# Bounds-checked token gather for the MoE blocks: empty slots marked out of range, token numbers shifted by T, and the gather ring cleared first

A Trainium2 kernel in raw Bass, reviewed for correctness before it was run.

## The reference

~~~python
import math
import jax, jax.numpy as jnp
from jax import lax
import numpy as np
D_MODEL = 1024
BATCH = 1
SEQ = 512
DEPTH = 1
N_Q_HEADS = 16
N_KV_HEADS = 2
HEAD_DIM = 64
Q_GROUP = N_Q_HEADS // N_KV_HEADS
WINDOW = 128
BLOCK = 128
ATTN_W = N_Q_HEADS * HEAD_DIM
KV_W = N_KV_HEADS * HEAD_DIM
N_BUCKETS = 32
MAX_DISTANCE = 128
LRU_W = D_MODEL
LRU_BLOCKS = 8
LRU_BW = LRU_W // LRU_BLOCKS
CONV_W = 4
LRU_C = 8.0
N_EXPERTS = 16
N_GROUPS = 4
EXPERTS_PER_GROUP = N_EXPERTS // N_GROUPS
TOP_K = 2
EXPERT_FF = 512
ALPHA = (2 * DEPTH) ** 0.25
BETA = (8 * DEPTH) ** -0.25
LN_EPS = 1e-5
IN_SPLITS = (ATTN_W, KV_W, KV_W, LRU_W, LRU_W, D_MODEL, D_MODEL)
IN_W = sum(IN_SPLITS)
kernel_name = "hybrid_swa_rglru_grouped_moe_deepnorm_adaln"
def _layer_norm(x, g, b):
    xf = x.astype(jnp.float32)
    mu = xf.mean(-1, keepdims=True)
    var = jnp.square(xf - mu).mean(-1, keepdims=True)
    return ((xf - mu) * lax.rsqrt(var + LN_EPS) * g + b).astype(x.dtype)
def _t5_causal_bucket(dist):
    max_exact = N_BUCKETS // 2
    d = np.maximum(dist, 0)
    df = np.maximum(d, 1).astype(np.float32)
    large = max_exact + (np.log(df / max_exact) / math.log(MAX_DISTANCE / max_exact)
                         * (N_BUCKETS - max_exact)).astype(np.int32)
    large = np.minimum(large, N_BUCKETS - 1)
    return np.where(d < max_exact, d, large).astype(np.int32)
def _sliding_window_attention(q, k, v, rel_bias, sink):
    b, s, _ = q.shape
    nb = s // BLOCK
    q = q.reshape(b, nb, BLOCK, N_KV_HEADS, Q_GROUP, HEAD_DIM)
    def band(t):
        t = t.reshape(b, nb, BLOCK, N_KV_HEADS, HEAD_DIM)
        prev = jnp.pad(t[:, :-1], ((0, 0), (1, 0), (0, 0), (0, 0), (0, 0)))
        return jnp.concatenate([prev, t], axis=2)
    kb, vb = band(k), band(v)
    logits = jnp.einsum('bnqkgd,bnskd->bnkgqs', q, kb,
                        preferred_element_type=jnp.float32) * (HEAD_DIM ** -0.5)
    qi = np.arange(BLOCK)[:, None]
    sj = np.arange(2 * BLOCK)[None, :]
    dist = qi + BLOCK - sj
    in_window = (dist >= 0) & (dist < WINDOW)
    key_valid = (np.arange(nb)[:, None] * BLOCK - BLOCK + sj) >= 0
    mask = in_window[None] & key_valid[:, None, :]
    bias = rel_bias.astype(jnp.float32)[_t5_causal_bucket(dist)]
    bias = jnp.transpose(bias, (2, 0, 1)).reshape(N_KV_HEADS, Q_GROUP, BLOCK, 2 * BLOCK)
    logits = jnp.where(mask[None, :, None, None], logits + bias, -jnp.inf)
    sink_l = sink.astype(jnp.float32).reshape(N_KV_HEADS, Q_GROUP, 1, 1)
    m = jnp.maximum(logits.max(-1, keepdims=True), sink_l)
    p = jnp.exp(logits - m)
    probs = p / (p.sum(-1, keepdims=True) + jnp.exp(sink_l - m))
    out = jnp.einsum('bnkgqs,bnskd->bnqkgd', probs.astype(v.dtype), vb)
    return out.reshape(b, s, ATTN_W)
def _rg_lru(xb, conv_w, conv_b, wa, ba, wx, bx, lam):
    b, s, w = xb.shape
    xp = jnp.pad(xb, ((0, 0), (CONV_W - 1, 0), (0, 0)))
    xc = conv_b + sum(conv_w[j] * xp[:, j:j + s] for j in range(CONV_W))
    xh = xc.reshape(b, s, LRU_BLOCKS, LRU_BW)
    r = jax.nn.sigmoid(jnp.einsum('bshi,hij->bshj', xh, wa).reshape(b, s, w) + ba)
    i = jax.nn.sigmoid(jnp.einsum('bshi,hij->bshj', xh, wx).reshape(b, s, w) + bx)
    log_a = -LRU_C * r.astype(jnp.float32) * jax.nn.softplus(-lam.astype(jnp.float32))
    a = jnp.exp(log_a)
    inp = jnp.sqrt(-jnp.expm1(2.0 * log_a)) * (i * xc).astype(jnp.float32)
    def combine(lhs, rhs):
        a1, b1 = lhs
        a2, b2 = rhs
        return a1 * a2, a2 * b1 + b2
    _, h = lax.associative_scan(combine, (a, inp), axis=1)
    return h.astype(xb.dtype)
def _grouped_moe(u, router_w, router_b, w_gate, w_up, w_down):
    b, s, d = u.shape
    t = u.reshape(b * s, d)
    logits = jnp.dot(t, router_w, preferred_element_type=jnp.float32) + router_b.astype(jnp.float32)
    scores = jax.nn.softmax(logits, axis=-1)
    grouped = scores.reshape(-1, N_GROUPS, EXPERTS_PER_GROUP)
    group_score = lax.top_k(grouped, TOP_K)[0].sum(-1)
    g_sel = jnp.argmax(group_score, axis=-1)
    in_group = jnp.take_along_axis(grouped, g_sel[:, None, None], axis=1)[:, 0]
    w_top, i_top = lax.top_k(in_group, TOP_K)
    expert_idx = g_sel[:, None] * EXPERTS_PER_GROUP + i_top
    w_top = w_top / w_top.sum(-1, keepdims=True)
    combine = jnp.sum(jax.nn.one_hot(expert_idx, N_EXPERTS, dtype=jnp.float32)
                      * w_top[..., None], axis=1)
    h = jax.nn.silu(jnp.einsum('td,edf->tef', t, w_gate)) * jnp.einsum('td,edf->tef', t, w_up)
    h = h * combine[..., None].astype(h.dtype)
    out = jnp.einsum('tef,efd->td', h, w_down)
    return out.reshape(b, s, d)
def setup_inputs(seed: int = 0) -> dict:
    key = jax.random.key(seed)
    ks = jax.random.split(key, 24)
    def nrm(k, shape, scale):
        return jax.random.normal(k, shape, jnp.float32) * scale
    x = nrm(ks[0], (BATCH, SEQ, D_MODEL), 1.0)
    c = nrm(ks[1], (BATCH, D_MODEL), 1.0)
    ada_w = nrm(ks[2], (DEPTH, D_MODEL, 6 * D_MODEL), D_MODEL ** -0.5)
    ada_b = nrm(ks[3], (DEPTH, 6 * D_MODEL), 0.02)
    w_in = nrm(ks[4], (DEPTH, D_MODEL, IN_W), D_MODEL ** -0.5)
    v_lo = ATTN_W + KV_W
    w_in = w_in.at[:, :, v_lo:v_lo + KV_W].multiply(BETA)
    attn_sink = nrm(ks[5], (DEPTH, N_Q_HEADS), 0.5)
    rel_bias = nrm(ks[6], (N_BUCKETS, N_Q_HEADS), 0.5)
    conv_w = nrm(ks[7], (DEPTH, CONV_W, LRU_W), CONV_W ** -0.5)
    conv_b = nrm(ks[8], (DEPTH, LRU_W), 0.02)
    lru_wa = nrm(ks[9], (DEPTH, LRU_BLOCKS, LRU_BW, LRU_BW), LRU_BW ** -0.5)
    lru_ba = nrm(ks[10], (DEPTH, LRU_W), 0.02)
    lru_wx = nrm(ks[11], (DEPTH, LRU_BLOCKS, LRU_BW, LRU_BW), LRU_BW ** -0.5)
    lru_bx = nrm(ks[12], (DEPTH, LRU_W), 0.02)
    a_c = jax.random.uniform(ks[13], (DEPTH, LRU_W), jnp.float32, minval=0.9, maxval=0.999)
    a0 = a_c ** (1.0 / LRU_C)
    lru_lambda = jnp.log(a0) - jnp.log1p(-a0)
    w_out = nrm(ks[14], (DEPTH, D_MODEL, D_MODEL), D_MODEL ** -0.5 * BETA)
    ln1_g = 1.0 + nrm(ks[15], (DEPTH, D_MODEL), 0.02)
    ln1_b = nrm(ks[16], (DEPTH, D_MODEL), 0.02)
    router_w = nrm(ks[17], (D_MODEL, N_EXPERTS), D_MODEL ** -0.5)
    router_b = nrm(ks[18], (N_EXPERTS,), 0.01)
    moe_w_gate = nrm(ks[19], (DEPTH, N_EXPERTS, D_MODEL, EXPERT_FF), D_MODEL ** -0.5)
    moe_w_up = nrm(ks[20], (DEPTH, N_EXPERTS, D_MODEL, EXPERT_FF), D_MODEL ** -0.5)
    moe_w_down = nrm(ks[21], (DEPTH, N_EXPERTS, EXPERT_FF, D_MODEL), EXPERT_FF ** -0.5 * BETA)
    ln2_g = 1.0 + nrm(ks[22], (DEPTH, D_MODEL), 0.02)
    ln2_b = nrm(ks[23], (DEPTH, D_MODEL), 0.02)
    return {"x": x, "c": c, "ada_w": ada_w, "ada_b": ada_b, "w_in": w_in,
            "attn_sink": attn_sink, "rel_bias": rel_bias, "conv_w": conv_w, "conv_b": conv_b,
            "lru_wa": lru_wa, "lru_ba": lru_ba, "lru_wx": lru_wx, "lru_bx": lru_bx,
            "lru_lambda": lru_lambda, "w_out": w_out, "ln1_g": ln1_g, "ln1_b": ln1_b,
            "router_w": router_w, "router_b": router_b, "moe_w_gate": moe_w_gate,
            "moe_w_up": moe_w_up, "moe_w_down": moe_w_down, "ln2_g": ln2_g, "ln2_b": ln2_b}
def reference(x, c, ada_w, ada_b, w_in, attn_sink, rel_bias, conv_w, conv_b,
              lru_wa, lru_ba, lru_wx, lru_bx, lru_lambda, w_out, ln1_g, ln1_b,
              router_w, router_b, moe_w_gate, moe_w_up, moe_w_down, ln2_g, ln2_b):
    split_at = np.cumsum(IN_SPLITS)[:-1].tolist()
    c_act = jax.nn.silu(c)
    for l in range(DEPTH):
        mod = (c_act @ ada_w[l] + ada_b[l])[:, None, :]
        shift1, scale1, gate1, shift2, scale2, gate2 = jnp.split(mod, 6, axis=-1)
        u = x * (1.0 + scale1) + shift1
        q, k, v, lru_x, lru_gate, gate_a, gate_b = jnp.split(u @ w_in[l], split_at, axis=-1)
        y_a = _sliding_window_attention(q, k, v, rel_bias, attn_sink[l])
        y_b = _rg_lru(lru_x, conv_w[l], conv_b[l], lru_wa[l], lru_ba[l], lru_wx[l], lru_bx[l],
                      lru_lambda[l]) * jax.nn.gelu(lru_gate)
        y = jax.nn.sigmoid(gate_a) * y_a + jax.nn.sigmoid(gate_b) * y_b
        x = _layer_norm(ALPHA * x + gate1 * (y @ w_out[l]), ln1_g[l], ln1_b[l])
        u = x * (1.0 + scale2) + shift2
        f = _grouped_moe(u, router_w, router_b, moe_w_gate[l], moe_w_up[l], moe_w_down[l])
        x = _layer_norm(ALPHA * x + gate2 * f, ln2_g[l], ln2_b[l])
    return x
_drawn_inputs = setup_inputs
def setup_inputs(seed=0):
    import zlib
    import numpy as np
    out = dict(_drawn_inputs(seed))
    spreads = {}
    factors = {'attn_sink': 21.858,
     'lru_ba': 22.091,
     'lru_bx': 15.055,
     'ln2_g': 22.672,
     'ln2_b': 23.321,
     'router_b': 4.851,
     'rel_bias': 3.096}
    for name, (base, spread) in spreads.items():
        noise = np.random.default_rng([zlib.crc32(name.encode()), seed]).standard_normal(out[name].shape)
        drawn = base * np.exp(spread * noise) if base else spread * noise
        out[name] = __import__('jax').numpy.asarray(drawn.astype(out[name].dtype))
    for name, factor in factors.items():
        out[name] = (out[name] * factor).astype(out[name].dtype)
    return out
~~~

## The kernel before

This version passed the check below.

Parts that the change does not touch are left out, as marked.

~~~python
import math
from contextlib import ExitStack
import numpy as np
import concourse.bass as bass
from concourse import mybir
ALU = mybir.AluOpType
ACT = mybir.ActivationFunctionType
AX = mybir.AxisListType
F32 = mybir.dt.float32
F32R = mybir.dt.float32r
BF16 = mybir.dt.bfloat16
I32 = mybir.dt.int32
U32 = mybir.dt.uint32
P = 128
D = 1024
KT = D // P
T = 512
NT = T // P
NQ, HD = 16, 64
WIN = 128
NBUCKET, MAXDIST = 32, 128
NE, GRP, EPG = 16, 4, 4
FF = 512
FT = FF // P
ALPHA = 2 ** 0.25
EPS = 1e-5
LRU_C = 8.0
MASKED = -1e30
COL_Q, COL_K, COL_V, COL_LX = 0, 1024, 1152, 1280
COL_LG, COL_GA, COL_GB = 2304, 3328, 4352
TILES = ([("k", 0, COL_K), ("v", 0, COL_V)]
         + [("lx", i, COL_LX + P * i) for i in range(KT)]
         + [("q", i, COL_Q + P * i) for i in range(KT)]
         + [("lg", i, COL_LG + P * i) for i in range(KT)]
         + [("gb", i, COL_GB + P * i) for i in range(KT)]
         + [("ga", i, COL_GA + P * i) for i in range(KT)])
NPROJ = len(TILES)
AT = {(kind, i): s for s, (kind, i, _) in enumerate(TILES)}
NSLOT = NPROJ + 1
SPLITS = ([[s + 2] for s in range(39)] + [[41, 42], [43, 44], [45, 46], [47, 48], [49]])
OUT_ORDER = [(t, k) for t in range(2) for k in range(KT)] + [(2, 0), (3, 0), (2, 1), (3, 1)] + [(t, k) for t in (2, 3) for k in range(2, KT)]
NU = 16
START = [13 + (3 * n) // 2 for n in range(NU)]
UNIT_AT = {s: n for n, s in enumerate(START)}
NA2 = 16
A2_BUFS = 3
A2_AT = [3 + (10 * n) // NA2 for n in range(NA2)]
SUB = 32
NOVER = 31
NBLK = NE + NOVER
TCOL = NBLK + 5
ZERO_ROW = (NBLK + 3) * SUB
NSLOTS = 3
ZERO_FROM = list(range(NE, NBLK + 4, 4))
ZERO_AT = 20
C_ID, C_LOW, C_HOT, C_TOK, C_EXP, C_LT, C_GT, C_COLG, C_SEL, C_END = 0, 128, 256, 640, 644, 660, 676, 692, 693, 709
C_IOTA, C_ROW, C_FLIP, C_SEQ = C_END, C_END + 64, C_END + 64 + P, C_END + 64 + 2 * P
FIRST, MORE, LAST, NUM, ORDER = 0, NE, 2 * NE, 3 * NE, 3 * NE + 1
NCTRL = ORDER + NE
NFREE = NE - 3
def constants():
    c = np.zeros((P, C_END + 64 + 3 * P), np.float32)
    c[:, C_ID:C_ID + P] = np.eye(P)
    c[:, C_LOW:C_LOW + P] = np.triu(np.ones((P, P)), 1)
    dist = np.arange(383) - 127
    exact = NBUCKET // 2
    d = np.maximum(dist, 0)
    df = np.maximum(d, 1).astype(np.float32)
    large = exact + (np.log(df / exact) / math.log(MAXDIST / exact) * (NBUCKET - exact)).astype(np.int32)
    bucket = np.where(d < exact, d, np.minimum(large, NBUCKET - 1))
    for j in range(383):
        if 0 <= dist[j] < WIN:
            c[bucket[j], C_HOT + j] = 1.0
        else:
            c[NBUCKET, C_HOT + j] = MASKED
    c[NBUCKET, C_HOT + 383] = MASKED
    c[:, C_TOK:C_TOK + NT] = np.arange(P)[:, None] + P * np.arange(NT)[None]
    c[:, C_EXP:C_EXP + NE] = np.arange(NE)
    i, j = np.arange(4)[:, None], np.arange(4)[None]
    c[:, C_LT:C_LT + 16] = np.where(i < j, 0.0, np.where(i > j, np.finfo(np.float32).tiny, 3e38)).ravel()
    c[:, C_SEL:C_SEL + NE] = np.arange(P)[:, None] % 32 == np.arange(NE)[None]
    c[:, C_COLG] = np.arange(P) // SUB
    c[:, C_IOTA:C_IOTA + 64] = np.arange(64)
    c[:, C_FLIP:C_FLIP + P] = np.eye(P)[::-1]
    c[:, C_SEQ:C_SEQ + P] = np.arange(P)
    c[:, C_ROW:C_ROW + P] = np.arange(P) % SUB
    return c
def hybrid_layer(nc, x, c, ada_w, ada_b, w_in, attn_sink, rel_bias, conv_w, conv_b, lru_wa, lru_ba,
                 lru_wx, lru_bx, lru_lambda, w_out, ln1_g, ln1_b, router_w, router_b, moe_w_gate,
                 moe_w_up, moe_w_down, ln2_g, ln2_b, consts, out):
    def dram(name, shape, dt=F32):
        return nc.dram_tensor(name, shape, dt, kind="Internal").ap()
    bias_vec_d = dram("bias_vec_d", [NQ, 384])
    mod_d = dram("mod_d", [2, 4, 512])
    u2_d = dram("u2_d", [T, D])
    y_d = dram("y_d", [(NBLK + 4) * SUB, D])
    ctx = ExitStack()
    with ctx:
        base = 16512
        top = [base]
        def region(nbytes):
            at = top[0]
            top[0] += nbytes
            assert top[0] <= 229344, top[0]
            return at
        def at(offset, name, shape, dt=F32):
            size = 4 * int(np.prod(shape[1:]))
            assert offset + size <= 229344, name
            return nc.alloc_sbuf_tensor_at(name, shape, dt, offset=offset), offset + size
        KB = 1024
        R_S = region(5 * KB + 768)
        R_A = region(16 * KB)
        R_B = region(16 * KB)
        R_W = region(36 * KB)
        R_Q = region(16 * KB)
        R_U = region(32 * KB)
        R_Y = region(16 * KB)
        R_Z = region(32 * KB)
        R_T = region(38 * KB)
# ... lines 120 to 124 left out
        small.at = R_S
        cst = small("cst", [P, C_END])
        ident = cst[:, C_ID:C_ID + P]
        ones = small("ones", [P, P])
        pcol = small("pcol", [P, 64])
# ... lines 130 to 145 left out
        yrow = small("yrow", [P, 2, NT], U32)
        idn = [small(f"idn{i}", [P, 1], U32) for i in range(2)]
        x_sb, _ = at(R_A, "x_sb", [P, NT, D])
        uT, _ = at(R_B, "uT", [P, KT, T])
# ... lines 150 to 229 left out
        sc = route("sc", [P, NT, NE])
        cge = route("cge", [P, 256])
        cgt = route("cgt", [P, 256])
        rank = route("rank", [P, NT * GRP, EPG])
# ... lines 234 to 258 left out
        at_pos = route("at_pos", [P, 2, NT, P], F32R)
        at_blk = route("at_blk", [P, 2, NT, TCOL], F32R)
        at_w = route("at_w", [P, 2, NT, TCOL])
        wtok = route("wtok", [P, 2, NT])
        assert route.at <= R_A + 16 * KB, route.at - R_A
# ... lines 264 to 270 left out
        o = R_T + 16 * KB
        xring = []
        for i in range(2):
            t_, o = at(o, f"xring{i}", [P, 256])
            xring.append(t_)
        xs, o = at(o, "xs", [P, KT, SUB])
        hsil, o = at(o, "hsil", [P, 256])
        h_sb, o = at(o, "h_sb", [P, FF // 4])
        hT, o = at(o, "hT", [P, FT, SUB])
        ysb = [at(R_W + 32 * KB + KB * i, f"ysb{i}", [P, 256])[0] for i in range(4)]
        gate2c, o = at(o, "gate2c", [P, 256])
        wcol, o = at(o, "wcol", [P, 64])
        g1r, o = at(o, "g1r", [P, D])
        b1r, o = at(o, "b1r", [P, D])
        idx, o = at(o, "idx", [P, TCOL], U32)
        o = (o + 31) // 32 * 32
        ctrl, o = at(o, "ctrl", [P, NCTRL], I32)
        assert o <= R_T + 38 * KB
        o = (o + 31) // 32 * 32
        tokf, o = at(o, "tokf", [P, TCOL])
        o = (o + 31) // 32 * 32
        iota_tok, o = at(o, "iota_tok", [P, P])
        scat = []
        for i in range(NT - 1):
            t_, o = at(o, f"scat{i}", [P, 4, P])
            scat.append(t_)
        assert o <= R_T + 38 * KB
        scat.append(at(R_T + 16 * KB, "scat_last", [P, 4, P])[0])
        g2r, be2r = g1r, b1r
        fsum = small("fsum", [P, NT, 3])
        fin = [[at(home + 4 * KB * i, f"fin{i}{j}", [P, D])[0] for j, home in enumerate((R_B, R_Z, R_Q))]
               for i in range(NT)]
        psum = ctx.enter_context(nc.psum_tensor("psum", [P, 8, 512], F32))
# ... lines 304 to 306 left out
        XB = (1, 2, 3, 5)
# ... lines 308 to 310 left out
        def sem(name):
            return ctx.enter_context(nc.semaphore(name))
# ... lines 313 to 318 left out
        dn_in = [sem(f"dn_in{i}") for i in range(NSLOTS)]
        gath = [sem(f"gath{i}") for i in range(2)]
        iota_in = sem("iota_in")
        bias_dma, bias_in0, bias_in1, flip_in = sem("bias_dma"), sem("bias_in0"), sem("bias_in1"), sem("flip_in")
# ... lines 323 to 330 left out
        names = """setup_done pcol_ps bvec_ps xT_ps u_even u_odd mod1_ps mod1_sb u_hi u_lo split_hi split_lo proj_ps evac
            pcol_sb exp_small dve_order c_done bvec_sb conv_done lr_ps li_ps er_done ti_done
            ix_done ta_done m2_done sqrt_done h_done sc_ps mod1_row logit_done exp_done pt_ps pt_sb o_ps pn_done
            ya_done sq_done g_arg g_tanh gelu_done yb_done y_done y_hi y_lo ada2_used
            mod2_raw mod2_row wout_ps wo_used ln_sqrt_in ln_sqrt x1_done u2_done u2T_ps u2T_sb part_ps part_sb logits_ps
            rt_exp_in rt_exp m_done pos_ps ctrl_done pool_went pe_went y_zero z_done idx_ready onehots idx_ps slotw wcol_ps
            fin_z fin_s fin_sqrt xs_rdy gu_ps silu_done h_done_m
            hT_sb d_ps y_ev fin_n fin_out v_ps v_sb idn_done pool_in t_done a2_done route_done exp_table pr_done pos_made x1_sum x1_mean
            scat_done scat_ps""".split()
        S = {n: sem(n) for n in names}
# ... lines 341 to 356 left out
        def _(sp):
# ... lines 358 to 380 left out
            def load_bias(hg):
                if hg >= 2:
                    sp.wait_ge(S["logit_done"], 4 * (hg - 1))
                for par in range(2):
                    src = bass.AP(bias_vec_d.tensor, (4 * hg + par) * 384, [[1, P], [2 * 384, 2], [1, 256]])
                    sp.dma_start(bias[hg % 2][:, par, :, :], src).then_inc(bias_in[hg % 2], 16)
            sp.wait_ge(S["mod1_ps"], 8)
            sp.dma_start(wax[:, 0, :, :], lru_wa[0].rearrange("h i j -> i h j")).then_inc(lruw_in, 16)
# ... lines 389 to 426 left out
            for m in range(2):
                for half in range(2):
                    sp.wait_ge(S["wo_used"], 2 * m + half + 1)
                    piece(1, 1, m, half)
            for half in range(2):
                sp.wait_ge(S["wo_used"], 5 + half)
                sp.dma_start(wdn[1][:, 2 * half:2 * half + 2, :], wd_v[1][:, half, :, :]).then_inc(dn_in[1], 16)
            sp.wait_ge(S["wo_used"], KT)
            sp.dma_start(iota[:, :], consts[:, C_IOTA:C_IOTA + 64 + P]).then_inc(iota_in, 16)
            for g in range(4):
                sp.dma_start(gate2c[32 * g:32 * g + 32, :],
                             mod_flat[2 * D + 256 * g:2 * D + 256 * g + 256].partition_broadcast(32)).then_inc(ln1_in, 16)
            sp.dma_start(iota_tok[:, :], consts[:, C_SEQ:C_SEQ + P]).then_inc(ln1_in, 16)
            for half in range(2):
                piece(2, 2, 0, half)
# ... lines 442 to 471 left out
            with sp.Fori(1, 5) as trip:
                for slot in range(NSLOTS):
                    e = expert_at(bass.ds(3 * trip + (ORDER + slot), 1))
                    refill(e, slot, last_block(bass.ds(3 * trip + (LAST + slot - 3), 1)))
                e = expert_at(bass.ds(3 * trip + (ORDER + 3), 1))
                last = last_block(bass.ds(3 * trip + LAST, 1))
                sp.wait_ge(S["gu_ps"], last + 1)
                for half in range(2):
# ... lines 480 to 489 left out
        def _(pool):
# ... lines 491 to 493 left out
            pool.dma_start(flip[:, :], consts[:, C_FLIP:C_FLIP + P]).then_inc(flip_in, 16)
            pool.wait_ge(S["proj_ps"], 1)
            for n in range(NA2):
                j, half = n // 2, n % 2
                if n == A2_BUFS:
                    for h in range(2):
                        for g in range(4):
                            lo_ = 2 * D + (4 * h + g) * 512
                            gg = (g + 2 * h) % 4
                            pool.dma_start(adab2[32 * gg:32 * gg + 32, h, :],
                                           ada_b[0, lo_:lo_ + 512].partition_broadcast(32)).then_inc(late_in, 16)
                    for h, v in enumerate((ln1_g, ln1_b)):
                        for g in range(2):
                            pool.dma_start(ln1row[64 + 32 * g:96 + 32 * g, h, :],
                                           v[0, g * 512:(g + 1) * 512].partition_broadcast(32)).then_inc(late_in, 16)
                    pool.dma_start(rw[:, :, 0:NE], router_w.rearrange("(k p) e -> p k e", p=P)).then_inc(late_in, 16)
                    pool.dma_start(rbr[:, :], router_b.rearrange("(a e) -> a e", a=1)).then_inc(late_in, 16)
                if n >= A2_BUFS:
                    pool.wait_ge(S["ada2_used"], n - A2_BUFS + 1)
                pool.dma_start(ada2[n % A2_BUFS][:, :], ada_v[:, j, (2 + 2 * half) * D:(4 + 2 * half) * D])\
                    .then_inc(ada2_sem[n % A2_BUFS], 16)
            pool.wait_ge(S["ada2_used"], NA2)
            pool.memset(zrow[:, :], 0.0).then_inc(S["z_done"], 1)
            pool.wait_ge(S["z_done"], 1)
            pool.wait_ge(mod2_out, 16 * 8)
            for n, first in enumerate(ZERO_FROM):
                pool.wait_ge(S["proj_ps"], ZERO_AT + n)
                blocks_ = min(4, NBLK + 4 - first)
                pool.dma_start(y_d[first * SUB:(first + blocks_) * SUB, :], zrow[0:blocks_ * SUB, :]).then_inc(S["y_zero"], 16)
            pool.wait_ge(S["y_zero"], 16 * len(ZERO_FROM))
            for q in u2_st:
                pool.wait_ge(q, 16)
            pool.wait_ge(S["idx_ready"], 1)
            def gather(par):
                pool.indirect_dma_start(xring[par][:, :], None, u2_g,
                                        bass.IndirectOffsetOnAxis(ap=idn[par][:, 0:1], axis=0)).then_inc(gath[par], 16)
            for par in range(2):
                pool.tensor_copy(idn[par][:, :], idx[:, par:par + 1]).then_inc(S["idn_done"], 1)
                pool.wait_ge(S["idn_done"], par + 1)
                gather(par)
            pool.wait_ge(S["ctrl_done"], 1)
            last = pool.value_load(ctrl[0:1, LAST + NE - 1:LAST + NE], min_val=NE - 1, max_val=NBLK - 1)
            base = (last // 4) * 4
            third_last = pool.value_load(ctrl[0:1, LAST + NE - 3:LAST + NE - 2], min_val=NE - 3, max_val=NBLK - 3)
            def next_gather(b, par):
                pool.wait_ge(S["xs_rdy"], b + 1)
                pool.sem_inc(S["pool_went"], 1)
                pool.tensor_copy(idn[par][:, :], idx[:, bass.ds(b + 2, 1)]).then_inc(S["idn_done"], 1)
                pool.wait_ge(S["idn_done"], b + 3)
                pool.sem_inc(S["pool_went"], 1)
                gather(par)
            with pool.Fori(0, base, 4) as b:
                for j in range(4):
                    next_gather(b + j, j % 2)
            for j in range(2):
                next_gather(base + j, j)
            for q in y_st:
                pool.wait_ge(q, base * 16 + 64)
            pool.sem_inc(S["pool_went"], 1)
            pool.wait_ge(S["gu_ps"], third_last + 1)
            pool.sem_inc(S["pool_went"], 1)
            for t in range(NT):
                for r in range(2):
                    pool.indirect_dma_start(fin[t][1 + r][:, :], None, y_d,
                                            bass.IndirectOffsetOnAxis(ap=yrow[:, r, t:t + 1], axis=0)).then_inc(fgather[t], 16)
        @block.scalar
        def _(act):
            A = act.activation
            act.dma_start(ccol[:, :], c[0].rearrange("(p j) -> p j", j=8)).then_inc(small_in, 16)
            act.dma_start(cst[:, C_ID:C_ID + P], consts[:, C_ID:C_ID + P]).then_inc(id_in, 16)
            act.wait_ge(S["setup_done"], 6)
            for g in range(4):
                act.dma_start(adab1[32 * g:32 * g + 1, :], ada_b[0, g * 512:(g + 1) * 512].rearrange("(a n) -> a n", a=1))\
                    .then_inc(adab_in, 16)
            for j, (a, b) in enumerate(((conv_w[0].rearrange("j (k p) -> (j k) p", p=P), 32),
# ... lines 569 to 573 left out
                act.dma_start(prm[r:r + b, :], a).then_inc(param_in, 16)
            act.dma_start(cst[:, P:C_END], consts[:, P:C_END]).then_inc(const_in, 16)
            act.wait_ge(small_in, 16)
            A(tiny[:, 0, :], ccol[:, :], ACT.Exp, scale=-1.0).then_inc(S["exp_small"], 1)
# ... lines 578 to 612 left out
            def evacuate(s):
# ... lines 614 to 631 left out
                elif kind == "gb":
                    act.wait_ge(S["gelu_done"], min(KT, KT - 1 + i))
                    if i >= 2:
                        act.wait_ge(S["yb_done"], i - 1)
                    A(gt[i % 2][:, :], b, ACT.Tanh, scale=0.5).then_inc(S["evac"], 1)
                else:
                    act.wait_ge(S["yb_done"], min(KT, KT - 1 + i))
                    if i >= 2:
                        act.wait_ge(S["y_done"], i - 1)
# ... lines 641 to 771 left out
            def y_store(b, q):
                act.wait_ge(S["y_ev"], b + 2)
                for g in range(4):
                    act.dma_start(y_v[g, bass.ds(b * SUB, SUB), :], ysb[q][32 * g:32 * g + 32, :]).then_inc(y_st[q], 16)
            for b in range(4):
                gated(b)
# ... lines 778 to 788 left out
            for j in range(1, 4):
                act.wait_ge(S["h_done_m"], base * 2 + 2 * j)
                gated(base + j)
            def moments(t):
# ... lines 793 to 804 left out
        def _(dve):
            V = nc.vector
# ... lines 807 to 881 left out
            for s in range(NPROJ + 2):
# ... lines 883 to 907 left out
                if n is not None:
# ... lines 909 to 920 left out
                    chain(V.scalar_tensor_tensor(negm[:, r, :], mx[:, r, :], -1.0, nsink[:, 4 * hg:4 * hg + 4],
                                                 ALU.mult, ALU.min))
                    V.tensor_tensor(sm[:, r, :], negm[:, r, :], nsink[:, 4 * hg:4 * hg + 4], ALU.subtract)\
                        .then_inc(S["logit_done"], 1)
# ... lines 925 to 993 left out
            for t in range(NT):
# ... lines 995 to 998 left out
                else:
                    dve.wait_ge(S["wo_used"], KT)
                if t >= 1:
                    dve.wait_ge(S["u2_done"], t)
# ... lines 1003 to 1018 left out
                V.scalar_tensor_tensor(u2[t][:, :], zt[:, :], rstd[:, t:t + 1], b2r[:, :], ALU.mult, ALU.add).then_inc(S["u2_done"], 1)
            dve.wait_ge(S["wo_used"], KT)
            mark(V.tensor_copy(low_b[:, :], cst[:, C_LOW:C_LOW + P]))
            mark(V.tensor_copy(ones_b[:, :], ones[:, :]))
            dve.wait_ge(S["logits_ps"], NT)
# ... lines 1024 to 1032 left out
            def ranks(out3, in3, n):
                i_of = in3.unsqueeze(3).to_broadcast([P, n, 4, 4])
                j_of = in3.unsqueeze(2).to_broadcast([P, n, 4, 4])
                ge = cge[:, 0:16 * n].rearrange("p (g i j) -> p g i j", i=4, j=4)
                flat = cge[:, 0:16 * n].rearrange("p (g m) -> p g m", m=16)
                chain(V.tensor_tensor(ge, i_of, j_of, ALU.subtract))
                chain(V.tensor_tensor(flat, flat, cst[:, C_LT:C_LT + 16].unsqueeze(1).to_broadcast([P, n, 16]), ALU.is_ge))
                chain(V.tensor_reduce(out3, cge[:, 0:16 * n].rearrange("p (g i j) -> p g j i", i=4, j=4), AX.X, ALU.add))
            sc3 = sc[:, :, :].rearrange("p t (g e) -> p (t g) e", g=GRP)
            ranks(rank[:, :, :], sc3, 16)
# ... lines 1043 to 1047 left out
            for r in range(2):
                v = r2[:, r, :, :].rearrange("p t (g e) -> p (t g) e", g=GRP)
                k_ = mark(V.scalar_tensor_tensor(v, rank[:, :, :], float(r), gb_, ALU.is_equal, ALU.mult))
            dve.wait_ge(S["dve_order"], k_)
            V.tensor_tensor(mm[:, :, :], r2[:, 0, :, :], r2[:, 1, :, :], ALU.add).then_inc(S["m_done"], 1)
# ... lines 1053 to 1061 left out
            pos = bank[7][:, 0:64].rearrange("p (t e) -> p t e", t=NT)
            mark(V.tensor_scalar(cntq[:, :], bank[7][:, 64:80], 1.0 / SUB, None, ALU.mult))
            chain(V.tensor_tensor(t128[:, :, :, :], r2[:, :, :, :], pos.unsqueeze(1).to_broadcast(two), ALU.mult))
            dve.wait_ge(iota_in, 16)
            over = cge[:, 0:15 * NE].rearrange("p (e m) -> p e m", m=15)
            steps = iota[:, 1:16].unsqueeze(1)
            k_ovc = mark(V.tensor_tensor(over, cntq[:, :].unsqueeze(2).to_broadcast([P, NE, 15]),
# ... lines 1069 to 1072 left out
            dve.wait_ge(S["dve_order"], k_pr)
            k_wb = mark(V.tensor_scalar(prq[:, :, :], pr[:, :, :], 1.0 / SUB, None, ALU.mult))
            ebc = cst[:, C_EXP:C_EXP + NE]
            free = slice(3, NE)
            dve.wait_ge(S["dve_order"], k_ovc)
            k_key = mark(V.scalar_tensor_tensor(key[:, :], ovc[:, :], float(NE), ebc, ALU.mult, ALU.add))
            mark(V.tensor_scalar(blocks[:, :], ovc[:, :], 1.0, None, ALU.add))
            mark(V.tensor_copy(pos_e[:, 0:3], ebc[:, 0:3]))
# ... lines 1081 to 1085 left out
            among = [P, NFREE, NFREE]
            over_f = cge[:, 0:NFREE * NFREE].rearrange("p (e f) -> p e f", f=NFREE)
            k_s = mark(V.tensor_tensor(over_f, key[:, free].unsqueeze(2).to_broadcast(among),
                                       key[:, free].unsqueeze(1).to_broadcast(among), ALU.is_gt))
            dve.wait_ge(S["dve_order"], k_wb)
            k_wb = mark(V.tensor_reduce(wb[:, :, :].rearrange("p r t -> p (r t)"), within, AX.X, ALU.add))
            dve.wait_ge(S["dve_order"], k_s)
            k_s = mark(V.tensor_reduce(smaller[:, free], over_f, AX.X, ALU.add))
            dve.wait_ge(S["dve_order"], k_wb)
            V.scalar_tensor_tensor(pr[:, :, :], wb[:, :, :], -float(SUB), pr[:, :, :], ALU.mult, ALU.add).then_inc(S["pr_done"], 1)
            dve.wait_ge(S["dve_order"], k_s)
            k_d = mark(V.tensor_scalar(down2[:, free], smaller[:, free], -2.0, float(2 * NFREE - 1), ALU.mult, ALU.add))
            mark(V.tensor_scalar(ends[:, free], smaller[:, free], 0.0, float(NFREE), ALU.is_equal, ALU.mult))
            dve.wait_ge(S["dve_order"], k_d)
            chain(V.scalar_tensor_tensor(down2[:, free], smaller[:, free], 2.0, down2[:, free], ALU.mult, ALU.min))
            chain(V.scalar_tensor_tensor(pos_e[:, free], down2[:, free], 2.0, ends[:, free], ALU.add, ALU.add))
            square = [P, NE, NE]
            earlier = cge[:, 0:NE * NE].rearrange("p (e f) -> p e f", f=NE)
            chain(V.tensor_tensor(earlier, pos_e[:, :].unsqueeze(2).to_broadcast(square),
                                  pos_e[:, :].unsqueeze(1).to_broadcast(square), ALU.is_gt))
            chain(V.tensor_tensor(earlier, earlier, blocks[:, :].unsqueeze(1).to_broadcast(square), ALU.mult))
            chain(V.tensor_reduce(first_e[:, :], earlier, AX.X, ALU.add))
            k_fr = of_choice(fr[:, :, :], first_e[:, :].unsqueeze(1).unsqueeze(1).to_broadcast(two))
            dve.wait_ge(S["dve_order"], k_fr)
            chain(V.tensor_tensor(fr[:, :, :], fr[:, :, :], wb[:, :, :], ALU.add))
            for t in range(NT):
                for r in range(2):
                    V.tensor_scalar(at_blk[:, r, t, :], iota[:, 0:TCOL], fr[:, r, t:t + 1], cst[:, C_TOK + t:C_TOK + t + 1],
                                    ALU.is_equal, ALU.mult).then_inc(S["onehots"], 1)
            k_tok = mark(V.tensor_tensor(wtok[:, :, :], wr[:, :, :], wsum[:, :].unsqueeze(1).to_broadcast([P, 2, NT]), ALU.mult))
            dve.wait_ge(S["idx_ps"], 1)
            V.tensor_scalar(idx[:, :], bank[7][:, 128:128 + TCOL], 4.0, cst[:, C_COLG:C_COLG + 1], ALU.mult, ALU.add)\
                .then_inc(S["idx_ready"], 1)
            mark(V.tensor_copy(tokf[:, :], bank[7][:, 128:128 + TCOL]))
            dve.wait_ge(S["dve_order"], k_tok)
            for t in range(NT):
                for r in range(2):
                    V.tensor_scalar(at_w[:, r, t, :], iota[:, 0:TCOL], fr[:, r, t:t + 1], wtok[:, r, t:t + 1],
                                    ALU.is_equal, ALU.mult).then_inc(S["slotw"], 1)
            at_place = cge[:, 0:NE * NE].rearrange("p (q e) -> p q e", e=NE)
            picked = cgt[:, 0:NE * NE].rearrange("p (q e) -> p q e", e=NE)
            chain(V.tensor_tensor(at_place, pos_e[:, :].unsqueeze(1).to_broadcast(square),
                                  ebc.unsqueeze(2).to_broadcast(square), ALU.is_equal))
            def pick(col, of_expert):
                chain(V.tensor_tensor(picked, at_place, of_expert.unsqueeze(1).to_broadcast(square), ALU.mult))
                chain(V.tensor_reduce(ctrlf[:, col:col + NE], picked, AX.X, ALU.add))
            pick(ORDER, ebc)
            pick(MORE, ovc[:, :])
            def x_columns(n, landed):
                dve.wait_ge(gath[n], landed)
                V.transpose(xs[:, :, :].rearrange("p k i -> p (k i)"),
                            xring[n][:, :].rearrange("i (p k) -> i k p", k=KT)).then_inc(S["xs_rdy"], 1)
            x_columns(0, 16)
            pick(FIRST, first_e[:, :])
            chain(V.tensor_tensor(ctrlf[:, LAST:LAST + NE], ctrlf[:, FIRST:FIRST + NE], ctrlf[:, MORE:MORE + NE], ALU.add))
            chain(V.tensor_scalar(ctrlf[:, NUM:NUM + 1], ctrlf[:, LAST + NE - 1:LAST + NE], 1.0, None, ALU.add))
            V.tensor_copy(ctrl[:, :], ctrlf[:, :]).then_inc(S["ctrl_done"], 1)
            chain(V.tensor_scalar(yrf[:, :, :], fr[:, :, :], float(SUB), None, ALU.mult))
            chain(V.tensor_tensor(yrf[:, :, :], yrf[:, :, :], pr[:, :, :], ALU.add))
            last_f = ctrlf[:, LAST + NE - 1:LAST + NE]
            chain(V.tensor_scalar(whole[:, :], iota[:, 1:16], 4.0, last_f, ALU.mult, ALU.is_le))
            chain(V.tensor_reduce(first_late[:, :], whole[:, :], AX.X, ALU.add))
            mark(V.tensor_scalar(yrs[:, :, :], yrf[:, :, :], -float(ZERO_ROW), None, ALU.add))
            chain(V.tensor_scalar(first_late[:, :], first_late[:, :], 4.0 * SUB, None, ALU.mult))
            chain(V.scalar_tensor_tensor(yrs[:, :, :], yrf[:, :, :], first_late[:, 0:1], yrs[:, :, :], ALU.is_lt, ALU.mult))
            V.tensor_scalar(yrow[:, :, :], yrs[:, :, :], float(ZERO_ROW), None, ALU.add).then_inc(S["route_done"], 1)
            dve.wait_ge(S["route_done"], 1)
            dve.wait_ge(S["wcol_ps"], 1)
            chain(V.tensor_copy(wcol[:, 0:TCOL], bank[7][:, 256:256 + TCOL]))
            def next_x_columns(b, par, landed):
                dve.wait_ge(S["gu_ps"], b + 1)
                x_columns(par, landed)
            def gate_times_up(b, again=True):
                dve.wait_ge(S["silu_done"], b + 1)
# ... lines 1160 to 1177 left out
            def y_weighted(b, q, stored):
                dve.wait_ge(S["d_ps"], b + 1)
                dve.wait_ge(y_st[q], stored)
                V.scalar_tensor_tensor(ysb[q][:, :], bank[3][:, 0:256], wcol[:, bass.ds(b, 1)], gate2c[:, :],
                                       ALU.mult, ALU.mult).then_inc(S["y_ev"], 1)
            next_x_columns(0, 1, 16)
            gate_times_up(0, again=False)
            h_columns(0, again=False)
            dve.wait_ge(ln1_in, 16 * 7)
            mark(V.tensor_scalar(rstd[:, :], rstd[:, :], ALPHA, None, ALU.mult))
            chain(V.tensor_scalar(b1r[:, :], b1r[:, :], ALPHA, None, ALU.mult))
            settle(0)
            for b in range(1, NT):
                next_x_columns(b, (b + 1) % 2, 16 * ((b + 1) // 2) + 16)
                gate_times_up(b)
                h_columns(b)
                y_weighted(b - 1, b - 1, 64)
                settle(b)
            last = dve.value_load(ctrl[0:1, LAST + NE - 1:LAST + NE], min_val=NE - 1, max_val=NBLK - 1)
            base = (last // 4) * 4
            with dve.Fori(NT, base, 4) as b:
                for j in range(4):
                    next_x_columns(b + j, (j + 1) % 2, b * 8 + (16 * ((j + 1) // 2) + 16))
                    gate_times_up(b + j)
                    h_columns(b + j)
                    if j == 0:
                        y_weighted(b - 1, 3, b * 16)
                    else:
                        y_weighted(b + (j - 1), j - 1, b * 16 + 64)
            def scatter_rows(q):
                for t in range(NT):
                    V.tensor_scalar(scat[t][:, q, :], iota_tok[:, :], float(P * t), tokf[:, bass.ds(base + q, 1)],
                                    ALU.add, ALU.is_equal).then_inc(S["scat_done"], 1)
            for j in range(4):
                if j < 3:
                    next_x_columns(base + j, (j + 1) % 2, base * 8 + (16 * ((j + 1) // 2) + 16))
                gate_times_up(base + j)
                h_columns(base + j)
                if j == 0:
                    y_weighted(base - 1, 3, base * 16)
                else:
                    y_weighted(base + (j - 1), j - 1, base * 16 + 64)
                if j == 2:
                    dve.wait_ge(S["xs_rdy"], base + 4)
                    scatter_rows(0)
                    scatter_rows(1)
                if j == 3:
                    scatter_rows(2)
                    scatter_rows(3)
            y_weighted(base + 3, 3, base * 16 + 64)
            dve.wait_ge(rows_in, 16 * 5)
            dve.wait_ge(S["x1_done"], NT)
            def by_bank(row):
                return row.rearrange("p (g n) -> p g n", g=4)
            def residual(t):
                z = fin[t][0]
                dve.wait_ge(fgather[t], 32)
                if t < 2:
                    chain(V.tensor_tensor(x1[:, t, :], x1[:, t, :], fin[t][1][:, :], ALU.add))
                dve.wait_ge(S["scat_ps"], t + 1)
                V.tensor_tensor_reduce(by_bank(z[:, :]), by_bank(x1[:, t, :]), late_rows(t), 1.0, 0.0, ALU.add, ALU.add,
                                       fsum[:, t, 0:1]).then_inc(S["fin_z"], 1)
# ... lines 1240 to 1252 left out
        def _(pe):
# ... lines 1254 to 1261 left out
            for j in range(8):
                pe.wait_ge(ada1_sem[j], 16)
                modulate(j, ada1[:, j, :], bank[4], S["mod1_ps"])
                if j == 6:
# ... lines 1266 to 1270 left out
                    pe.wait_ge(const_in, 16)
                    mmul(psum[0:NQ, 6, 0:384], rbs[:, :], cst[0:NBUCKET + 1, C_HOT:C_HOT + 384], start=True, stop=True)\
                        .then_inc(S["bvec_ps"], 1)
            pe.wait_ge(S["mod1_row"], 1)
# ... lines 1275 to 1287 left out
            def project(s):
# ... lines 1289 to 1294 left out
                for k in range(KT):
                    if s == 0:
                        pe.wait_ge(S["u_lo"], k + 1)
                    mmul(bank[s % 2], h[:, k, :], uh[:, k, :], start=(k == 0), stop=False)
                    mmul(bank[s % 2], h[:, k, :], ul[:, k, :], start=False, stop=False)
                    ins = mmul(bank[s % 2], l[:, k, :], uh[:, k, :], start=False, stop=(k == KT - 1))
                ins.then_inc(S["proj_ps"], 1)
            for s in range(NPROJ):
# ... lines 1303 to 1399 left out
            def logits(t):
                pe.wait_ge(S["part_sb"], t + 1)
                o_ = bank[6][:, t * NE:(t + 1) * NE]
                mmul(o_, ones[0:1, :], rbr[:, :], start=True, stop=False, skip_group_check=True)
                mmul(o_, lgT[:, :], cst[:, C_SEL:C_SEL + NE], start=False, stop=True, skip_group_check=True)\
                    .then_inc(S["logits_ps"], 1)
            def out_product(t, n, k):
                o_ = bank[2 * (t % 2) + n]
                a, b = yh[:, k, t * P:(t + 1) * P], yl[:, k, t * P:(t + 1) * P]
                cols = slice(n * 512, (n + 1) * 512)
                mmul(o_, a, woh[k][:, cols], start=(k == 0), stop=False)
                mmul(o_, a, wol[k][:, cols], start=False, stop=False)
                return mmul(o_, b, woh[k][:, cols], start=False, stop=(k == KT - 1))
            def out_tiles():
                for t, k in OUT_ORDER:
# ... lines 1415 to 1426 left out
                    if t == NT - 1:
                        ins.then_inc(S["wo_used"], 1)
                    elif k == KT - 1:
                        ins.then_inc(S["wout_ps"], 2)
# ... lines 1431 to 1438 left out
            taken = mm[:, :, :].rearrange("p t e -> p (t e)")
            mmul(bank[7][:, 0:64], low_b[:, :], taken, start=True, stop=False, skip_group_check=True)
            for t in range(1, NT):
                mmul(bank[7][:, NE * t:64], ones_b[:, :], taken[:, 0:64 - NE * t], start=False, stop=(t == NT - 1),
# ... lines 1443 to 1465 left out
            slot_weights()
            def gate_up(b, slot, landed=None, first=False, again=True):
                gate = wg_first if first else wgu[slot][0]
                if not first or again:
# ... lines 1470 to 1480 left out
            def down(b, slot, landed):
# ... lines 1482 to 1488 left out
                ins.then_inc(S["d_ps"], 1)
            def more_blocks(first, more, slot, landed, of_first=False):
                with pe.If(more > 0):
                    with pe.Fori(0, more) as j:
# ... lines 1493 to 1530 left out
_INS = ["x", "c", "ada_w", "ada_b", "w_in", "attn_sink", "rel_bias", "conv_w", "conv_b", "lru_wa", "lru_ba",
        "lru_wx", "lru_bx", "lru_lambda", "w_out", "ln1_g", "ln1_b", "router_w", "router_b", "moe_w_gate",
        "moe_w_up", "moe_w_down", "ln2_g", "ln2_b"]
def kernel(**inputs):
# ... lines 1535 to 1538 left out
    for name in _INS + ["consts"]:
        a = constants() if name == "consts" else np.ascontiguousarray(inputs[name])
        arrays[f"in_{name}_dram"] = a
        args.append(nc.dram_tensor(f"in_{name}_dram", a.shape, mybir.dt.from_np(a.dtype), kind="ExternalInput").ap())
    out = nc.dram_tensor("out_0_dram", (1, T, D), F32, kind="ExternalOutput").ap()
# ... lines 1544 to 1547 left out
~~~

## The change

Each 32-slot expert block gathers its token rows from `u2_d`, and until now an empty slot fetched token 0 for nothing. Token numbers are now stored as `tok - T`, so an empty slot's zero becomes an index of at least `4 * T`, which `bounds_check=4 * T - 1, oob_is_err=False` makes the DMA skip. The new `C_TOP` column clamps the first slot of each 32-row group into range, so every gather still moves some rows. `xring` is zeroed once so that skipped rows hold finite data, and the late-row scatter compares against the shifted numbers.

~~~diff
--- before.py
+++ after.py
@@ -52,9 +52,9 @@
 ZERO_ROW = (NBLK + 3) * SUB
 NSLOTS = 3
 ZERO_FROM = list(range(NE, NBLK + 4, 4))
 ZERO_AT = 20
-C_ID, C_LOW, C_HOT, C_TOK, C_EXP, C_LT, C_GT, C_COLG, C_SEL, C_END = 0, 128, 256, 640, 644, 660, 676, 692, 693, 709
+C_ID, C_LOW, C_HOT, C_TOK, C_EXP, C_LT, C_GT, C_COLG, C_SEL, C_TOP, C_END = 0, 128, 256, 640, 644, 660, 676, 692, 693, 709, 710
 C_IOTA, C_ROW, C_FLIP, C_SEQ = C_END, C_END + 64, C_END + 64 + P, C_END + 64 + 2 * P
 FIRST, MORE, LAST, NUM, ORDER = 0, NE, 2 * NE, 3 * NE, 3 * NE + 1
 NCTRL = ORDER + NE
 NFREE = NE - 3
@@ -73,14 +73,15 @@
             c[bucket[j], C_HOT + j] = 1.0
         else:
             c[NBUCKET, C_HOT + j] = MASKED
     c[NBUCKET, C_HOT + 383] = MASKED
-    c[:, C_TOK:C_TOK + NT] = np.arange(P)[:, None] + P * np.arange(NT)[None]
+    c[:, C_TOK:C_TOK + NT] = np.arange(P)[:, None] + P * np.arange(NT)[None] - T
     c[:, C_EXP:C_EXP + NE] = np.arange(NE)
     i, j = np.arange(4)[:, None], np.arange(4)[None]
     c[:, C_LT:C_LT + 16] = np.where(i < j, 0.0, np.where(i > j, np.finfo(np.float32).tiny, 3e38)).ravel()
     c[:, C_SEL:C_SEL + NE] = np.arange(P)[:, None] % 32 == np.arange(NE)[None]
-    c[:, C_COLG] = np.arange(P) // SUB
+    c[:, C_COLG] = np.arange(P) // SUB + 4 * T
+    c[:, C_TOP] = np.where(np.arange(P) % SUB == 0, 4 * T - 1, 5 * T)
     c[:, C_IOTA:C_IOTA + 64] = np.arange(64)
     c[:, C_FLIP:C_FLIP + P] = np.eye(P)[::-1]
     c[:, C_SEQ:C_SEQ + P] = np.arange(P)
     c[:, C_ROW:C_ROW + P] = np.arange(P) % SUB
@@ -520,14 +521,19 @@
                 pool.wait_ge(S["proj_ps"], ZERO_AT + n)
                 blocks_ = min(4, NBLK + 4 - first)
                 pool.dma_start(y_d[first * SUB:(first + blocks_) * SUB, :], zrow[0:blocks_ * SUB, :]).then_inc(S["y_zero"], 16)
             pool.wait_ge(S["y_zero"], 16 * len(ZERO_FROM))
+            pool.wait_ge(S["wo_used"], KT)
+            for par in range(2):
+                pool.memset(xring[par][:, :], 0.0).then_inc(S["z_done"], 1)
+            pool.wait_ge(S["z_done"], 3)
             for q in u2_st:
                 pool.wait_ge(q, 16)
             pool.wait_ge(S["idx_ready"], 1)
             def gather(par):
                 pool.indirect_dma_start(xring[par][:, :], None, u2_g,
-                                        bass.IndirectOffsetOnAxis(ap=idn[par][:, 0:1], axis=0)).then_inc(gath[par], 16)
+                                        bass.IndirectOffsetOnAxis(ap=idn[par][:, 0:1], axis=0),
+                                        bounds_check=4 * T - 1, oob_is_err=False).then_inc(gath[par], 16)
             for par in range(2):
                 pool.tensor_copy(idn[par][:, :], idx[:, par:par + 1]).then_inc(S["idn_done"], 1)
                 pool.wait_ge(S["idn_done"], par + 1)
                 gather(par)
@@ -1113,10 +1119,11 @@
                     V.tensor_scalar(at_blk[:, r, t, :], iota[:, 0:TCOL], fr[:, r, t:t + 1], cst[:, C_TOK + t:C_TOK + t + 1],
                                     ALU.is_equal, ALU.mult).then_inc(S["onehots"], 1)
             k_tok = mark(V.tensor_tensor(wtok[:, :, :], wr[:, :, :], wsum[:, :].unsqueeze(1).to_broadcast([P, 2, NT]), ALU.mult))
             dve.wait_ge(S["idx_ps"], 1)
-            V.tensor_scalar(idx[:, :], bank[7][:, 128:128 + TCOL], 4.0, cst[:, C_COLG:C_COLG + 1], ALU.mult, ALU.add)\
-                .then_inc(S["idx_ready"], 1)
+            rows_of = cge[:, 0:TCOL]
+            chain(V.tensor_scalar(rows_of, bank[7][:, 128:128 + TCOL], 4.0, cst[:, C_COLG:C_COLG + 1], ALU.mult, ALU.add))
+            V.tensor_scalar(idx[:, :], rows_of, cst[:, C_TOP:C_TOP + 1], None, ALU.min).then_inc(S["idx_ready"], 1)
             mark(V.tensor_copy(tokf[:, :], bank[7][:, 128:128 + TCOL]))
             dve.wait_ge(S["dve_order"], k_tok)
             for t in range(NT):
                 for r in range(2):
@@ -1205,9 +1212,9 @@
                     else:
                         y_weighted(b + (j - 1), j - 1, b * 16 + 64)
             def scatter_rows(q):
                 for t in range(NT):
-                    V.tensor_scalar(scat[t][:, q, :], iota_tok[:, :], float(P * t), tokf[:, bass.ds(base + q, 1)],
+                    V.tensor_scalar(scat[t][:, q, :], iota_tok[:, :], float(P * t - T), tokf[:, bass.ds(base + q, 1)],
                                     ALU.add, ALU.is_equal).then_inc(S["scat_done"], 1)
             for j in range(4):
                 if j < 3:
                     next_x_columns(base + j, (j + 1) % 2, base * 8 + (16 * ((j + 1) // 2) + 16))
~~~

## The check

The check is the build for the chip, then a run in the instruction-level simulator with its race detector on. The run must end, and the outputs must be finite and agree with the reference within bounds. The ways it can end:

A. it passes
B. a data race: two accesses to the same memory (SBUF, PSUM or DRAM) that nothing orders, a PSUM bank conflict among them
C. a semaphore race: a wait that different increments can meet, or an increment or clear that is not ordered with a wait and can change what the wait sees
D. deadlock or hang: instructions wait on each other for ever, whether the build finds the cycle, the simulator stops, or the run times out
E. NaN or inf turns up in an output or on the way
F. wrong values: finite, but they differ from the reference by more than the check allows
G. a read of memory that was never written or still holds another tile's data, or an access out of bounds
H. the build refuses the kernel: no space, an operand or instruction that the hardware rules do not allow, or a check of the builder such as low-precision accumulation
I. the chip stops the program with an error

## The review, before the run

**Index arithmetic.** For token `tok` in group g, the matmul gives `tok - 512`. The new code forms `4*(tok-512) + g + 2048 = 4*tok + g`, at most 2047. `C_TOP` is 2047 on partitions with p % 32 == 0 and 2560 elsewhere, so no valid index changes. An empty slot gives 2048 + g. It is clamped to 2047 on four partitions and stays above the bound on the others. Shifted tokens lie in -512..-1, so none collides with the empty value 0, and -0.0 is harmless. These magnitudes need no more bits than before in the F32R product. Safe.

**Scatter.** `iota_tok + (P*t - T)` covers -512..-1 and matches `tokf`, which is also shifted. Empty slots match no token; before, they matched token 0 with weight 0. Safe.

**Skipped rows.** They keep zeros or an earlier block's finite rows. Their `wcol` is 0, so `y_weighted` writes 0. No NaN appears, because both ring tiles are filled before the first gather.

**Constants.** `C_TOP` = 709 and `C_END` = 710. The load `cst[:, P:C_END]` includes the new column, and the later offsets follow `C_END`. If `small` rounds to 32 bytes, 2836 and 2840 bytes both round to 2848. Low risk of a space refusal.

**Semaphores.** `z_done` goes 1, then 3. Pool waits for 1 and later for 3, so the memsets precede the gathers. `wo_used` reaches KT = 8 from PE without needing anything from Pool at that point. The `gath`, `idn_done` and `xs_rdy` counts are unchanged. No deadlock found.

**Memset of `xring`.** It occupies R_T + 16..18 KB. The memset runs after `pool.wait_ge(S["wo_used"], KT)` but before the waits on `u2_st` and `idx_ready` that used to precede the first write there. SP already overwrites `gate2c` at about R_T + 21 KB after the same wait, so the choice is plausible. The earlier tenants of those 2 KB are not visible, so some doubt remains about a layer-norm temporary there.

**Scratch in `cge`.** This place deserves the least trust. `rows_of = cge[:, 0:TCOL]` is written under `chain`, so the read by the `idx` instruction is ordered after it. The previous user of `cge`, the `first_e` reduction, is chained as well.

The `idx` instruction reads `rows_of` and increments only `idx_ready`, which DVE never waits on. DVE then issues the `tokf` copy, a wait for `k_tok` (a mark older than `idx`) and eight `at_w` instructions. Next it issues `chain(V.tensor_tensor(at_place, ...))`, where `at_place = cge[:, 0:NE * NE]` overwrites columns 0..51. The `chain` wait comes after that write has been issued. DVE's first wait that depends on `idx_ready` is `dve.wait_ge(gath[n], landed)` in `x_columns(0, 16)`, which is later still. No semaphore orders this write after that read.

Program order on one engine is all that remains, and this kernel does not rely on it elsewhere on DVE. `dve.wait_ge(S["xs_rdy"], base + 4)` guards only DVE's own earlier reads of `xring` before `scat_last` overwrites it. `dve.wait_ge(S["u2_done"], t)` in the first layer norm looks like the same guard for `zt`. All other visible reuses of `cge` are waited for through `dve_order`. The Trainium skill's VectorE page on perf modes says the pipeline drain between ops is not a data-visibility fence. On silicon this write-after-read would very likely give right values. A detector that orders accesses by semaphores would report it. Using scratch other than `cge` would close it.

**Values.** If the detector accepts in-order write-after-read and the `xring` bytes are free, the result should match the reference.

Chances: A 0.41, B 0.48, C 0.01, D 0.01, E 0.01, F 0.03, G 0.02, H 0.03, I 0.00

Forecast: B

## The result

The version failed with a data race.

~~~text
RaceCondition: Single-core race (core 0)
WRITE(cge_155) without proper synchronization with prior op READ(cge_155) which is DVE instruction #494, but this WRITE is only synchronized with DVE instructions through #493.
Prior Instruction I-2944 : DVE TensorScalarPtr wait:S[dve_order]>=241 out=[dt.uint32@idx_216_set:[[52, 128], [1, 52]]] in=[dt.float32@cge_155_set:[[256, 128], [1, 52]], dt.float32@cst_49_set+709:[[710, 128], [1, 1]]] op0=AluOpType.min reverse0=False op1=AluOpType.bypass reverse1=False apply_transpose=False is_tensor_scalar_addr=False is_scalar_tensor_tensor=False is_tensor_tensor_scan=False negate_second_output=False  update:S[idx_ready]++1
Current Instruction I-2955 : DVE TensorTensor out=[dt.float32@cge_155_set:[[256, 128], [1, 256]]] in=[dt.float32@pos_e_172_set:[[16, 128], [0, 16], [1, 16]], dt.float32@cst_49_set+644:[[710, 128], [1, 16], [0, 16]]] op=AluOpType.is_equal  update:S[dve_order]++1
~~~

## The repair

A later version passed the same check. Against the failing version:

~~~diff
--- before.py
+++ after.py
@@ -1114,19 +1114,19 @@
             k_fr = of_choice(fr[:, :, :], first_e[:, :].unsqueeze(1).unsqueeze(1).to_broadcast(two))
             dve.wait_ge(S["dve_order"], k_fr)
             chain(V.tensor_tensor(fr[:, :, :], fr[:, :, :], wb[:, :, :], ALU.add))
             for t in range(NT):
                 for r in range(2):
                     V.tensor_scalar(at_blk[:, r, t, :], iota[:, 0:TCOL], fr[:, r, t:t + 1], cst[:, C_TOK + t:C_TOK + t + 1],
                                     ALU.is_equal, ALU.mult).then_inc(S["onehots"], 1)
             k_tok = mark(V.tensor_tensor(wtok[:, :, :], wr[:, :, :], wsum[:, :].unsqueeze(1).to_broadcast([P, 2, NT]), ALU.mult))
             dve.wait_ge(S["idx_ps"], 1)
-            rows_of = cge[:, 0:TCOL]
+            rows_of = sel[:, :, :].rearrange("p g e -> p (g e)")[:, 0:TCOL]
             chain(V.tensor_scalar(rows_of, bank[7][:, 128:128 + TCOL], 4.0, cst[:, C_COLG:C_COLG + 1], ALU.mult, ALU.add))
             V.tensor_scalar(idx[:, :], rows_of, cst[:, C_TOP:C_TOP + 1], None, ALU.min).then_inc(S["idx_ready"], 1)
             mark(V.tensor_copy(tokf[:, :], bank[7][:, 128:128 + TCOL]))
             dve.wait_ge(S["dve_order"], k_tok)
             for t in range(NT):
                 for r in range(2):
                     V.tensor_scalar(at_w[:, r, t, :], iota[:, 0:TCOL], fr[:, r, t:t + 1], wtok[:, r, t:t + 1],
                                     ALU.is_equal, ALU.mult).then_inc(S["slotw"], 1)
             at_place = cge[:, 0:NE * NE].rearrange("p (q e) -> p q e", e=NE)
~~~

## Why

The fault is a missing order between two DVE instructions that share `cge`. The change put an intermediate there: `rows_of = cge[:, 0:TCOL]`, with `TCOL` = 47 + 5 = 52. The next instruction reads it: `V.tensor_scalar(idx[:, :], rows_of, cst[:, C_TOP:C_TOP + 1], None, ALU.min).then_inc(S["idx_ready"], 1)`. Shortly after, `at_place = cge[:, 0:NE * NE]` is written over all 256 columns, including those 52.

The order in code on DVE is as follows.

1. The multiply-add writes `rows_of` under `chain`, so it counts on `dve_order`.
2. The `min` instruction waits for that count and reads `rows_of`. It increments only `idx_ready`.
3. The copy to `tokf` follows. Then comes `dve.wait_ge(S["dve_order"], k_tok)`, and then eight `at_w` instructions, which increment `slotw`.
4. `chain(V.tensor_tensor(at_place, ...))` writes `cge`.

Between steps 2 and 4 the only DVE wait is for `k_tok`. That mark was taken before the multiply-add, so it says nothing about step 2. In the printed code DVE does not wait on `idx_ready`; Pool does. Pool's gather leads back to DVE through `dve.wait_ge(gath[n], landed)`, but that wait stands in `x_columns`, after `at_place`.

The tool's message matches this. The prior instruction, I-2944, is the `min`. It carries `wait:S[dve_order]>=241` and `update:S[idx_ready]++1`, reads 52 columns of `cge_155` and writes `idx_216`. It is DVE instruction #494. The current instruction, I-2955, is the `is_equal` that writes 256 columns of `cge_155`, and it shows no wait of its own. It is "only synchronized with DVE instructions through #493": the wait on I-2944 proved everything before it complete, and nothing since proved I-2944 complete. By code order #493 should be the chained multiply-add.

Before the change the `idx` instruction read `bank[7]` directly. The last reader of `cge` in the printed code was then the chained reduction into `first_e`, so the write of `at_place` was already ordered.

The repair is one line. `rows_of` now lies in `sel[:, :, :].rearrange("p g e -> p (g e)")[:, 0:TCOL]`. `at_place` therefore no longer overwrites bytes that the `min` reads. This removes the conflict itself instead of hiding it from the checker. The `min` still signals only `idx_ready`, so the repair also depends on nothing overwriting those bytes of `sel` without an order. The declaration and other uses of `sel` are not printed; the passing run is what shows that this holds.

That line is the whole difference. The memset of `xring`, the bounds-checked gather, the `C_TOP` clamp and the shifted token numbers are unchanged, and the repaired version passed with them. Apart from the scratch that the clamp reads, which is the racing read, they had no part in the failure. A wait on `idx_ready` in DVE before `at_place` would be another cure (not run).

The evidence does not show what output the failing version would have produced had it not been stopped.

## On a chip

Probably only the checker objects, although no run on a chip is shown. The Trainium skill's page "VectorE: DVE Perf Modes" reports stale data for a read that directly follows a write with no semaphore, cured by one intervening op. Here the order is a read and then a write, with nine DVE instructions between them in the code, so harm is unlikely, but nothing shown measures this case.

## The review in hindsight

The review was right, and its reason is the tool's reason. The deciding step was asking what the `idx` instruction signals and who waits for it: "increments only `idx_ready`, which DVE never waits on". It then followed DVE from there and showed that the mark `k_tok` is older than the read and that the `gath` wait comes after the write.

It also noticed the trap in `chain`: the wait belonging to `at_place` comes after that write has been issued, so it cannot protect the write. Both instructions it named are the ones in the message.

The one weak point is how evenly it split A and B. It left open whether the detector accepts program order on one engine. Its own reading pointed one way: the wait on `S["xs_rdy"]` before `scat_last` overwrites `xring`, and the `dve_order` waits before the other reuses of `cge`, are the work of a kernel that orders such accesses by semaphore. The doubts about the `xring` memset and its earlier tenants came to nothing, since the repaired version passes with them unchanged.

## What to carry to other kernels

When a change gives a scratch buffer a new use, list the next writer of that buffer and find the semaphore that proves the new reader finished, even if both run on the same engine. A reader that increments only a semaphore meant for another engine leaves its own engine without that proof unless a later wait or an explicit drain on that engine implies it. A wait for a mark taken before the read does not cover it, and neither does the wait that follows the overwriting instruction. Putting the intermediate in other memory moves the same question there: the next writer of that memory also has to be ordered after the read.
